# A change to a kernel

A Trainium2 kernel in raw Bass. Each change is traced through the code before it is run; then its result is given, and at the end why.

## The inputs

From the reference program:

~~~python
D_MODEL = 1024
BATCH = 1
SEQ = 256
DEPTH = 2
N_EVEN = (DEPTH + 1) // 2
N_ODD = DEPTH // 2
D_A = D_MODEL // 2
A_CONV = 3
D_B = D_MODEL // 2
POOL_WINDOWS = (2, 4, 8, 16)
POOL_GROUPS = len(POOL_WINDOWS)
POOL_GC = D_B // POOL_GROUPS
EV_IN = 3 * D_A + D_B
EV_MIX = D_A + D_B
D_C = D_MODEL // 2
HEAD_DIM = 64
H_C = D_C // HEAD_DIM
Q_BLOCK = 128
D_D = D_MODEL // 2
D_CONV = 31
OD_IN = 3 * D_C + H_C + 2 * D_D
OD_MIX = D_C + D_D
D_FF = int(math.ceil((8 * D_MODEL / 3) / 256) * 256)
ALPHA = (2.0 * DEPTH) ** 0.25
BETA = (8.0 * DEPTH) ** -0.25
LN_EPS = 1e-5
ATTN_HEADS = 8
ATTN_WIDTH = ATTN_HEADS * HEAD_DIM
GLA_HEADS = 4
GLA_DK = 64
GLA_DV = 128
GLA_K_WIDTH = GLA_HEADS * GLA_DK
GLA_V_WIDTH = GLA_HEADS * GLA_DV
GLA_GATE_RANK = 16
GLA_TAU = 16.0
GLA_CHUNK = 64
MIX_WIDTH = ATTN_WIDTH + GLA_V_WIDTH
IN_WIDTH = 3 * ATTN_WIDTH + 2 * GLA_K_WIDTH + 2 * GLA_V_WIDTH + GLA_GATE_RANK
D_FF_2 = -(-8 * D_MODEL // (3 * 256)) * 256
ROPE_THETA = 500000.0
def setup_inputs(seed=0):
    out = dict(first_inputs(seed))
    for name, value in second_inputs(seed + 1).items():
        if name != "x":
            out[name + "_2"] = value
    return out
def setup_inputs(seed=0):
    import zlib
    import numpy as np
    out = dict(_drawn_inputs(seed))
    spreads = {}
    factors = {'od_cn_b': 3.993}
    for name, (base, spread) in spreads.items():
        noise = np.random.default_rng([zlib.crc32(name.encode()), seed]).standard_normal(out[name].shape)
        drawn = base * np.exp(spread * noise) if base else spread * noise
        out[name] = __import__('jax').numpy.asarray(drawn.astype(out[name].dtype))
    for name, factor in factors.items():
        out[name] = (out[name] * factor).astype(out[name].dtype)
    return out
~~~

## The kernel

This version passes the check below. Parts that the changes do not touch are left out, as marked.

~~~python
from contextlib import ExitStack
import concourse.bass as bass
from concourse import mybir
ALU = mybir.AluOpType
ACT = mybir.ActivationFunctionType
AX_X = mybir.AxisListType.X
F32 = mybir.dt.float32
F32R = mybir.dt.float32r
I32 = mybir.dt.int32
P = 128
D = 1024
SEQ = 256
NT = SEQ // P
KD = D // P
CH = 512
D_FF = 2816
FC = 256
NC = D_FF // FC
KF = D_FF // P
HALF = D // 2
# ... lines 21 to 25 left out
HD = 64
# ... lines 27 to 41 left out
LAYERS = ("even", "odd", "hyb", "hyb")
# ... lines 43 to 45 left out
COLS = (EV_COLS, OD_COLS, HY_COLS, HY_COLS)
OD_F = 1536
# ... lines 48 to 53 stand in the diff
C_IDENT = 0
C_ONE = C_IDENT + P
# ... lines 56 to 60 left out
C_POOL = C_LEVEL + (len(LEVELS) - 1) * P
C_EYE = C_POOL + len(WINDOWS) * PAD
# ... lines 63 to 69 stand in the diff
LOOP = 3
MOVE_AFTER = {3: NC - 4, 7: NC - 3, 11: NC - 2, 13: NC - 1}
def shape_constants():
    import numpy as np
    c = np.zeros((P, N_CONST), np.float32)
# ... lines 75 to 90 left out
    for n, m in enumerate(LEVELS[1:]):
        blk = i // (2 * m)
        right = i // m % 2
# ... lines 94 to 97 left out
    c[:, C_EYE:C_EYE + 32] = np.tile(np.eye(32), (4, 1))
    return c
def tap_quads(taps):
    import numpy as np
    quads = np.zeros((4 * QUADS, HALF), np.float32)
# ... lines 103 to 108 stand in the diff
    def at(self, layer, i):
        return self.layers.index(layer) * self.per + i + 1
class Chain:
    def __init__(self, eng, sem):
        self.eng, self.sem, self.n = eng, sem, 0
# ... lines 114 to 119 left out
class Unit:
    def __init__(self, u, j=0):
        self.slot = u % N_W
        self.loads = u // N_W + j + 1
        self.n = u + N_W * j
        self.fresh = u < N_W
def blocks_kernel(nc, a, out):
    ctx = ExitStack()
    with ctx:
        top = [1280]
        def place(name, shape, dt, at=None):
            size = 4
            for n in shape[1:]:
                size *= n
            if at is None:
                at = top[0]
                top[0] += (size + 31) // 32 * 32
            return nc.alloc_sbuf_tensor_at(name, list(shape), dt, offset=at), at
        w_hi, _ = place("w_hi", [P, N_W, 2 * CH], F32R)
        w_lo, at_wl = place("w_lo", [P, N_W, 2 * CH], F32R)
        raw, _ = place("raw", [P, N_W, 2 * CH], F32, at_wl)
        x, _ = place("x", [P, NT, D], F32)
        a_hi, at_a = place("a_hi", [P, KD, SEQ], F32R)
        a_lo, _ = place("a_lo", [P, KD, SEQ], F32R)
        h_hi, at_h = place("h_hi", [P, KF, SEQ], F32R)
        h_lo, at_hl = place("h_lo", [P, KF, SEQ], F32R)
        rows, at_rows = place("rows", [P, 3, D], F32)
        nbuf, _ = place("nbuf", [P, D], F32)
        const, _ = place("const", [P, N_CONST], F32)
        pcol, _ = place("pcol", [P, 4, N_ROWS], F32)
        w_up, _ = place("w_up", [4 * RANK, 2, SEQ], F32)
        gate_w, _ = place("gate_w", [P, KD, 32 + GATES], F32R)
        low_w, _ = place("low_w", [P, KD, 2, 2, RANK], F32R)
        fbias, _ = place("fbias", [GATES, 1], F32)
        quads, _ = place("quads", [P, 2, QUADS, 4], F32)
        stat, _ = place("stat", [P, 160], F32)
        silu, at_s = place("silu", [P, 2, NT, FC], F32)
        glu, _ = place("glu", [P, 2, NT, FC], F32)
        turned, at_turned = place("turned", [P, LOOP, 4, 2, NT, 32], F32)
        moved, _ = place("moved", [P, LOOP, 4, 2 * NT, 32], F32)
        qk_moved, _ = place("qk_moved", [P, 4, 2, 4, NT, 32], F32)
# ... lines 161 to 167 stand in the diff
        def scratch(name, shape, slot):
            return place(name, shape, F32, int(at_m + 4096 * slot))[0]
        def late(name, shape, byte):
            return place(name, shape, F32, at_a + byte)[0]
        p_qk = scratch("p_qk", [P, NT, D], 0)
        qT, _ = place("qT", [P, 4, SEQ], F32, at_hl + Y_LO * SEQ * 4)
        kT, _ = place("kT", [P, 4, SEQ], F32, at_h)
        p_v = scratch("p_v", [P, NT, CH], 2)
        y_tok = scratch("y_tok", [P, NT, CH], 6)
        N_PROBS = 4
        probs = late("probs", [P, N_PROBS, 3 * P], 0)
        probsT = late("probsT", [P, 2, 3 * P], 6144)
        o_bias, _ = place("o_bias", [P, HEADS, 3 * P], F32, at_rows + 4 * D)
        cum_rows = nc.dram_tensor("cum_rows", (GATES, SEQ), F32, kind="Internal").ap()
        e_pc = scratch("e_pc", [P, NT, CH], 0)
        e_cT = scratch("e_cT", [P, 4, SEQ], 0)
        e_m = scratch("e_m", [P, 4, SEQ], 1)
        w_grp = scratch("w_grp", [P, 4, P], 4)
# ... lines 186 to 191 stand in the diff
        PADT = TAPS - 1
        o_d1 = scratch("o_d1", [P, NT, CH], 3)
        o_d2 = scratch("o_d2", [P, NT, CH], 4)
# ... lines 195 to 206 left out
        o_f, _ = place("o_f", [GATES, 4, SEQ], F32, at_s)
# ... lines 208 to 212 left out
        g_z, _ = place("g_z", [P, 2, SEQ], F32, at_s)
        g_e, _ = place("g_e", [P, 2, SEQ], F32, at_s + 2048)
        g_b, _ = place("g_b", [P, 2, SEQ], F32, at_s + 4096)
        g_lowT, _ = place("g_lowT", [4 * RANK, SEQ], F32, at_s + 6400)
        g_x = scratch("g_x", [P, 2, 2, SEQ], 6)
        g_att, _ = place("g_att", [P, 2 * GLA_H, P], F32, at_h + 4 * SEQ * 4)
        g_far, _ = place("g_far", [P, GLA_H, P], F32, at_hl + (Y_LO + 4) * SEQ * 4)
        ident = const[:, C_IDENT:C_IDENT + P]
# ... lines 221 to 238 left out
        ps = ctx.enter_context(nc.psum_tensor("ps", [P, 8, CH], F32))
        acc, tb = ps[:, 0:4, :], ps[:, 4:8, :]
        IN_BANK = ((0, 2), (1, 3))
# ... lines 242 to 270 left out
        def sem(name):
            return ctx.enter_context(nc.semaphore(name))
# ... lines 273 to 275 left out
        def stage(name, per, layers=None):
# ... lines 277 to 292 stand in the diff
            stage(n, NT, [k for k in bounds if not is_ln[k]]) for n in ("half_squared", "half_gained", "squared"))
        scaled = stage("scaled", NT, bounds)
        spread2 = stage("spread2", NT, [k for k in bounds if pre[k]])
        scaled2 = stage("scaled2", NT, [k for k in bounds if pre[k]])
# ... lines 297 to 303 stand in the diff
        o_gated, o_turned, o_padded = stage("o_gated", 3, [1]), stage("o_turned", 3, [1]), stage("o_padded", 1, [1])
        o_fsum, o_flow, o_fbiased, o_fcum = (stage(n, 1, [1]) for n in ("o_fsum", "o_flow", "o_fbiased", "o_fcum"))
        o_soft = stage("o_soft", 1, [1])
# ... lines 307 to 316 left out
        qk_squared, qk_in, q_joined = stage("qk_squared", 2, hyb), [sem(f"qk_in{s}") for s in range(2)], stage("q_joined", 1, hyb)
# ... lines 318 to 408 left out
        def right(ap, m):
# ... lines 410 to 412 left out
        def level_rows(h):
            return slice(GLA_DK * (h % 2), GLA_DK * (h % 2 + 1)), h // 2
        def kept_at(h, t):
# ... lines 416 to 434 stand in the diff
                for q in range(4):
                    k = slice(2 * q, 2 * q + 2)
                    load(Unit(unit0 + q, j), gate[:, k, c, :], up[:, k, c, :], True)
            def move(l, c):
                r = c % LOOP
                sp.wait_ge(h_turned.sem, h_turned.at(l, c))
                if c >= LOOP:
                    sp.wait_ge(h_low.sem, h_low.at(l, c - LOOP))
                elif l > 0:
                    sp.wait_ge(h_low.sem, h_low.at(l - 1, NC - 1))
# ... lines 445 to 448 left out
            def move_qk(l, part):
                sp.wait_ge(qk_squared.sem, qk_squared.at(l, part))
                for a in range(4):
                    for par in range(2):
                        sp.dma_start(qk_moved[64 * par:64 * (par + 1), a, part, :, :, :].rearrange("p b t j -> p (b t j)"),
                                     qk_square[32 * a:32 * (a + 1), par, :, part, :, :, :].rearrange("p u b t j -> p u (b t j)")
                                     ).then_inc(qk_in[part], 16)
# ... lines 456 to 474 stand in the diff
                    if LAYERS[l] == "hyb" and i in QK_MOVES:
# ... lines 476 to 485 left out
            for t in range(NT):
                for h in range(2):
                    half = slice(CH * h, CH * (h + 1))
                    sp.wait_ge(x_ready.sem, x_ready.at(NB - 1, 2 * t + h))
                    sp.dma_start(out[0, P * t:P * (t + 1), half], x[:, t, half]).then_inc(out_done, 16)
            sp.wait_ge(out_done, 16 * 2 * NT)
        @block.tensor
        def _(pe):
            def three_passes(bank, hi, lo, v, part, first, last):
                wh, wl = w_hi[:, v.slot, part], w_lo[:, v.slot, part]
                nc.tensor.matmul(ps[:, bank, :], hi, wh, start=first, stop=False)
                nc.tensor.matmul(ps[:, bank, :], hi, wl, start=False, stop=False)
                return nc.tensor.matmul(ps[:, bank, :], lo, wh, start=False, stop=last)
# ... lines 499 to 522 left out
            def channel_chunk(l, units, c, free_bank, hook):
                for half in range(2):
                    free_bank(c, half)
                for second in range(2):
                    for q, v in enumerate(units):
                        if not second:
                            pe.wait_ge(w_low, v.n + 1)
                        for half in range(2):
                            o = ps[:, in_bank(l, c)[half], SEQ * second:SEQ * (second + 1)]
                            b = 2 * half + second
                            for i in range(2):
                                k, part = 2 * q + i, slice(CH * i + P * b, CH * i + P * (b + 1))
                                wh, wl = w_hi[:, v.slot, part], w_lo[:, v.slot, part]
                                nc.tensor.matmul(o, wh, a_hi[:, k, :], start=(k == 0), stop=False)
                                nc.tensor.matmul(o, wl, a_hi[:, k, :], start=False, stop=False)
                                mm = nc.tensor.matmul(o, wh, a_lo[:, k, :], start=False, stop=(k == KD - 1))
                            if (second, q, half) == (1, 3, 0):
                                mm.then_inc(acc_done, 1)
                        if second:
                            mm.then_inc(w_used, 1)
                        if q % 2:
                            hook(c, 2 * second + q // 2)
            def spin(n):
# ... lines 546 to 590 stand in the diff
            def first_chunks(l, phase, u0, banks, free_bank, hook):
                kk = 2 * l + (phase == "C")
                for t in range(NT):
                    for c in range(2):
                        free_bank(c, t)
                        for q in range(4):
                            if c == 0 and q % 2 == 0:
                                pe.wait_ge(x_low.sem, x_low.at(kk, 2 * t + q // 2))
# ... lines 599 to 601 left out
                            pe.wait_ge(w_low, v.n + 1)
                            mm = in_unit(v, q, banks[c][t], t)
                            if t == 1:
                                mm.then_inc(w_used, 1)
                            elif q == 3:
                                mm.then_inc(acc_done, 1)
                            if t == 1:
                                hook(c, q)
            def out_units(l, units, t, halves=(0, 1)):
                for i in units:
# ... lines 612 to 614 left out
                    mm = rows_unit(Unit(U_B[l] + i), h_hi[:, k, :], h_lo[:, Y_LO + k, :], i == 0, i == KD - 1, (t,), halves)
# ... lines 616 to 619 left out
            def down(l):
# ... lines 621 to 627 left out
                for t in range(NT - final):
                    for k in range(joint, KF):
# ... lines 630 to 633 left out
                        mm = rows_unit(Unit(U_D[l] + k), h_hi[:, k, :], h_lo[:, k, :], False, k == KF - 1, (t,))
                        if t == 1:
                            mm.then_inc(w_used, 1)
                        elif k == KF - 1:
                            mm.then_inc(acc_done, 1)
                if final:
                    for h in range(2):
                        for k in range(joint, KF):
                            mm = rows_unit(Unit(U_D[l] + k), h_hi[:, k, :], h_lo[:, k, :], False, k == KF - 1, (1,), (h,))
                            if h:
# ... lines 644 to 655 stand in the diff
                    pe.wait_ge(x_ready.sem, x_ready.at(kk - 1, 2 * t + h))
                    for b in range(4):
                        for r in range(2):
                            group = slice(GROUP * r, GROUP * (r + 1))
                            tr = nc.tensor.transpose(tb[:, 2 * h + r, GROUP * b:GROUP * (b + 1)],
                                                     src[group, CH * h + P * b:CH * h + P * (b + 1)], ident[group, group])
                    tr.then_inc(x_turned.sem, 1)
            def turn_blocks(bank, src, col, st):
                for b in range(4):
                    for t in range(NT):
                        for r in range(2):
                            group, at = slice(GROUP * r, GROUP * (r + 1)), GROUP * (2 * b + t)
                            tr = nc.tensor.transpose(tb[:, bank + r, at:at + GROUP], src[group, t, col + P * b:col + P * (b + 1)],
                                                     ident[group, group])
                tr.then_inc(st.sem, 1)
            def turn_y_tile(t, src):
                for b in range(4):
                    for r in range(2):
                        group = slice(GROUP * r, GROUP * (r + 1))
                        tr = nc.tensor.transpose(tb[:, 2 * t + r, GROUP * b:GROUP * (b + 1)], src[group, P * b:P * (b + 1)],
                                                 ident[group, group])
                tr.then_inc(y_turned.sem, 1)
            def turn_tile(bank, src, st):
                for b in range(4):
                    tr = nc.tensor.transpose(ps[:, bank, P * b:P * (b + 1)], src[:, P * b:P * (b + 1)], ident)
                tr.then_inc(st.sem, 1)
            def forget_gates(bank, st):
                pe.wait_ge(tiny_done, 1)
                o = tb[0:32 + GATES, bank, 0:SEQ]
                for k in range(KD):
                    nc.tensor.matmul(o, gate_w[:, k, :], a_hi[:, k, :], start=(k == 0), stop=False)
                    mm = nc.tensor.matmul(o, gate_w[:, k, :], a_lo[:, k, :], start=False, stop=(k == KD - 1))
                mm.then_inc(st.sem, 1)
            def low_rank(l, bank, st):
                pe.wait_ge(tiny_done, 1)
                o = tb[0:2 * RANK, bank, 0:SEQ]
                for k in range(KD):
                    both = low_w[:, k, l - 2, :, :].rearrange("p s r -> p (s r)")
                    nc.tensor.matmul(o, both, a_hi[:, k, :], start=(k == 0), stop=False)
# ... lines 695 to 707 stand in the diff
                    pe.wait_ge(e_pooled.sem, e_pooled.at(0, 0))
                    pe.wait_ge(e_act.sem, e_act.at(0, 3))
                    pe.wait_ge(grp_in, 16)
                    for i in range(2):
                        for g in range(2 * i, 2 * i + 2):
                            mm = nc.tensor.matmul(tb[:, i, SEQ * (g % 2):SEQ * (g % 2 + 1)], w_grp[:, g, :], e_pool[:, g, :],
                                                  start=True, stop=True)
                        mm.then_inc(e_turned.sem, 1)
# ... lines 716 to 724 left out
            def odd_hook(c, q):
                if (c, q) == (0, 2):
                    forget_gates(2, o_fsum)
                if (c, q) == (2, 0):
                    pe.wait_ge(o_gated.sem, o_gated.at(1, 0))
                    for b in range(2):
                        for t in range(NT):
                            tr = nc.tensor.transpose(tb[:, 0, SEQ * b + P * t:SEQ * b + P * (t + 1)],
# ... lines 733 to 954 left out
            def turn_y(l, ready, first, tiles=range(NT)):
                src = g_o if ready is g_normed else o_tok if LAYERS[l] == "odd" else y_tok
                for t in tiles:
                    pe.wait_ge(ready.sem, ready.at(l, t))
                    if LAYERS[l] == "hyb":
                        turn_y_tile(t, src[:, t, :])
                    else:
                        turn_tile(4 + t, src[:, t, :], y_turned)
            for l in every:
# ... lines 964 to 971 stand in the diff
                if l == 0:
                    first_rows(hook)
                else:
                    first_chunks(l, "A", U_A[l], IN_BANK, free_in, hook)
# ... lines 976 to 999 left out
        def _(act):
            chain = Chain(act, act_step)
            fed = [0]
            def half_high(u, i):
# ... lines 1004 to 1013 stand in the diff
                    act.wait_ge(w_used, v.n - N_W + 1)
                nc.scalar.activation(w_hi[:, v.slot, :], raw[:, v.slot, :], ACT.Copy).then_inc(w_high, 1)
# ... lines 1016 to 1019 left out
            def x_split(kk, t):
                for h in range(2):
                    act.wait_ge(x_turned.sem, x_turned.at(kk, 2 * t + h))
                    nc.scalar.activation(as_groups(a_hi[:, 4 * h:4 * h + 4, P * t:P * (t + 1)]), by_group(2 * h),
                                         ACT.Copy).then_inc(x_high.sem, 1)
# ... lines 1025 to 1073 left out
            def chunk_out(l, c, t):
# ... lines 1075 to 1077 left out
                bank, f = acc[:, IN_BANK[c % 2][t], :], ACT.Copy
# ... lines 1079 to 1086 left out
                scale = -SCALE if (LAYERS[l], c) == ("hyb", 1) else 1.0
# ... lines 1088 to 1096 stand in the diff
                if c == 2:
                    for i in range(2):
# ... lines 1099 to 1104 stand in the diff
                                         scale=pcol[:, g, R_PSCALE:R_PSCALE + 1]).then_inc(e_high.sem, 1)
                for i in range(2):
                    act.wait_ge(e_dve.sem, e_dve.at(0, 2 + i))
                    nc.scalar.activation(h_hi[:, 2 * i:2 * i + 2, :], e_y[:, 2 * i:2 * i + 2, :], ACT.Copy).then_inc(e_high.sem, 1)
                feed(U_C[0])
                act.wait_ge(params_in, PARAMS)
                nc.scalar.activation(gate_w[:, :, 0:GATES], tiny_raw[:, :, 0:GATES], ACT.Copy)
                nc.scalar.activation(low_w[:, :, :, 0, :], tiny_raw[:, :, GATES:].rearrange("p k (l r) -> p k l r", l=2),
                                     ACT.Copy).then_inc(tiny_high, 1)
# ... lines 1114 to 1265 left out
            def split_y(l, which):
                for i in which:
                    b, t = y_part(l, i)
                    act.wait_ge(y_turned.sem, y_turned.at(l, i))
                    nc.scalar.activation(y_view(l, h_hi[:, b:b + 4, P * t:P * (t + 1)]), turned_y(l, t),
                                         ACT.Copy).then_inc(y_high.sem, 1)
            def silu_part(l, c, r, t):
# ... lines 1273 to 1275 left out
                nc.scalar.activation(silu[:, FFN_BUF[r], t, :], ps[:, ffn_bank(c, r, t), 0:FC], ACT.Silu).then_inc(silu_done, 1)
            def ffn_split(l, c, r, n):
                act.wait_ge(moved_in[r], n)
# ... lines 1279 to 1294 stand in the diff
                order = [(0, 0), (1, 0), (0, 1), (1, 1)] if l else [(0, 0), (0, 1), (1, 0), (1, 1)]
                order += [(c, t) for c in range(2, NA[l]) for t in range(NT)]
                for c, t in order:
# ... lines 1298 to 1303 left out
                    if l == 0 and (c, t) == (0, 1):
                        act.dma_start(const[:, C_POOL:N_CONST], a["shape_consts"][:, C_POOL:N_CONST]).then_inc(const_in, 16)
# ... lines 1306 to 1359 left out
        def _(dve):
# ... lines 1361 to 1363 left out
            def low(v):
                dve.wait_ge(w_high, v.n + 1)
                V.tensor_tensor(w_lo[:, v.slot, :], raw[:, v.slot, :], w_hi[:, v.slot, :].bitcast(F32), ALU.subtract).then_inc(w_low, 1)
# ... lines 1367 to 1370 left out
            def half_low(u, i):
                if i:
                    dve.wait_ge(w_high, u + 1)
                elif u:
                    dve.wait_ge(left_high, u)
                else:
                    dve.wait_ge(first_high, 1)
# ... lines 1378 to 1388 stand in the diff
                    part = slice(4 * h, 4 * h + 4), slice(P * t, P * (t + 1))
                    V.tensor_tensor(as_groups(a_lo[:, part[0], part[1]]), by_group(2 * h),
                                    as_groups(a_hi[:, part[0], part[1]].bitcast(F32)), ALU.subtract).then_inc(x_low.sem, 1)
            def boundary(k, t, first=0, second=0):
                l, ffn = divmod(k, 2)
                xt = x[:, t, :]
                dve.wait_ge(rows_in, rows_at(k))
                if (k, t) == (NB - 1, 1):
                    dve.wait_ge(half_squared.sem, half_squared.at(k, t))
                else:
# ... lines 1399 to 1404 stand in the diff
                            chain.step(ins)
# ... lines 1406 to 1421 left out
                    for h in range(2):
                        part = slice(CH * h, CH * (h + 1))
# ... lines 1424 to 1454 left out
                else:
# ... lines 1456 to 1465 left out
                    for h in range(2):
                        part = slice(CH * h, CH * (h + 1))
                        if t == 0:
                            V.tensor_scalar(nbuf[:, part], nbuf[:, part], rstd2[:, t:t + 1], None, ALU.mult).then_inc(x_ready.sem, 1)
# ... lines 1470 to 1481 left out
            def even_step(c):
                if c == 1:
                    for i in range(2):
                        dve.wait_ge(e_act.sem, e_act.at(0, i))
# ... lines 1486 to 1491 stand in the diff
                            w = pcol[:, b, R_EVCONV + 2 - tap:R_EVCONV + 3 - tap]
# ... lines 1493 to 1497 left out
                if c == 2:
# ... lines 1499 to 1507 left out
                    chain.step(V.tensor_tensor(e_sA[:, 2:4, 7:W], e_sB[:, 2:4, 7:W], e_sB[:, 2:4, 3:W - 4], ALU.add))
                    chain.settle()
                    chain.step(V.tensor_tensor(e_sB[:, 3, 15:W], e_sA[:, 3, 15:W], e_sA[:, 3, 7:W - 8], ALU.add))
                    chain.settle()
                    dve.wait_ge(const_in, 16 * 2)
                    sums = (e_sA, e_sB, e_sA, e_sB)
                    for g in range(4):
                        chain.step(V.tensor_tensor(e_edge[:, g, :], sums[g][:, g, PAD:2 * PAD],
                                                   const[:, C_POOL + PAD * g:C_POOL + PAD * (g + 1)], ALU.mult))
                        chain.step(V.scalar_tensor_tensor(e_pool[:, g, :], sums[g][:, g, PAD:], 1.0 / WINDOWS[g], e_u[:, g, PAD:],
                                                          ALU.mult, ALU.subtract))
                    chain.settle()
                    V.tensor_tensor(e_pool[:, :, 0:PAD], e_edge[:, :, :], e_u[:, :, PAD:2 * PAD], ALU.subtract).then_inc(e_pooled.sem, 1)
            def even_rest():
                for g in range(4):
                    dve.wait_ge(e_high.sem, e_high.at(0, 1 + 2 * (g // 2)))
                    V.scalar_tensor_tensor(h_lo[:, Y_LO + 4 + g, :], tb[:, g // 2, SEQ * (g % 2):SEQ * (g % 2 + 1)],
                                           pcol[:, g, R_PSCALE:R_PSCALE + 1], h_hi[:, 4 + g, :].bitcast(F32),
                                           ALU.mult, ALU.subtract).then_inc(e_low.sem, 1)
# ... lines 1527 to 1546 left out
            def convolve(n):
                for _ in range(min(n, len(taps))):
                    k, b = taps.pop(0)
                    w, src = pcol[:, b, R_DW + k:R_DW + k + 1], o_pad[:, b, k:k + SEQ]
# ... lines 1551 to 1559 left out
            def gate(t):
# ... lines 1561 to 1566 left out
                for i in range(2):
                    part = slice(P * (2 + i), P * (3 + i))
                    four = [u[:, t, part].rearrange("p (g c) -> p g c", g=4).unsqueeze(2).broadcast_to([P, 4, 4, 32])
                            for u in (o_d1, o_d2)]
                    done(V.tensor_tensor(o_rep[i][:, t, :, :, :], four[0], four[1], ALU.mult))
            def odd_step(c, end):
                if c == 1:
                    dve.wait_ge(quads_in, 16)
                    dve.wait_ge(const_in, 16 * 2)
                    eye = const[:, C_EYE:C_EYE + 32].unsqueeze(1).broadcast_to([P, 4 * QUADS, 32])
                    for i in range(2):
                        V.tensor_tensor(o_w[i][:, :, :, :].rearrange("p q g c -> p (q g) c"), eye,
                                        quads[:, i, :, :].rearrange("p q g -> p (q g)").unsqueeze(2).broadcast_to([P, 4 * QUADS, 32]),
                                        ALU.mult).then_inc(o_built.sem, 1)
                    for t in range(NT):
# ... lines 1582 to 1584 left out
                        if t == 0:
                            dve.wait_ge(o_flow.sem, o_flow.at(1, 0))
                            V.tensor_tensor(o_f[:, 0, :], tb[0:GATES, 2, 0:SEQ], o_f[:, 0, :], ALU.add).then_inc(o_fbiased.sem, 1)
                    dve.wait_ge(o_soft.sem, o_soft.at(1, 0))
                    chain.step(V.scalar_tensor_tensor(o_f[:, 0, :], o_f[:, 0, :], 0.0, o_f[:, 3, :], ALU.min, ALU.subtract))
                    chain.settle()
                    dve.wait_ge(const_in, 16 * 3)
                    ones = const[0:GATES, C_ONE:C_ONE + 1].broadcast_to([GATES, SEQ])
                    V.tensor_tensor_scan(o_f[:, 1, :], ones, o_f[:, 0, :], 0.0, ALU.mult, ALU.add).then_inc(o_fcum.sem, 1)
                    dve.wait_ge(o_turned.sem, o_turned.at(1, 0))
                    dve.wait_ge(o_gated.sem, o_gated.at(1, 2))
# ... lines 1596 to 1799 left out
            def split_y(l, which):
                for i in which:
                    b, t = y_part(l, i)
                    tok = slice(P * t, P * (t + 1))
# ... lines 1804 to 1817 left out
            def ffn_split(l, c, r):
                dve.wait_ge(h_high.sem, c + h_high.at(l, 0))
                hi, lo = (u[:, :, :].rearrange("p (c b) (t a j) -> p c (b t) a j", b=2, t=NT, a=4)[:, c, :, :, :]
                          for u in (h_hi, h_lo))
                src = moved[:, r, :, :, :].rearrange("p a f j -> p f a j")
                V.tensor_tensor(lo, src, hi.bitcast(F32), ALU.subtract).then_inc(h_low.sem, 1)
            V.memset(nbuf[:, 0:P + SEQ], 0.0).then_inc(blank_set, 1)
# ... lines 1825 to 1839 stand in the diff
                if l:
# ... lines 1841 to 1958 left out
def kernel(**inputs):
    import concourse.bacc as bacc
    import numpy as np
    from concourse.bass_utils import run_bass_kernel_spmd
    nc = bacc.Bacc("TRN2", target_bir_lowering=False, num_devices=1, dynamic_dma_scratch_size=1024)
# ... lines 1964 to 1969 stand in the diff
    result = run_bass_kernel_spmd(nc, [arrays], core_ids=[0])
    return result.results[0]["out"]
~~~

## The check

Each version is built for the chip and then run in the instruction-level simulator with its race detector on. The run must end, and the outputs must be finite and agree with the reference within bounds. A version can fail by a data race, a semaphore race, a deadlock, NaN or inf, wrong values, a read of memory that it has not written, or a refusal by the build. The simulator fills memory that was never written with NaN and refuses most reads of bytes that still belong to an earlier tile. The race detector takes semaphore waits and drains, with what follows from them, as order. Queue order serves between TensorE's matmuls and transposes, except in the row-tile case below; on another engine it does not order a compute instruction's write after an earlier compute instruction's read, whatever the distance. It also counts as data races, when nothing orders them, two engines on one PSUM bank and 32-partition quadrant, reads included; two matmuls from different row tiles of one tiling mode into one bank and quadrant; and two Pool instructions in which different Q7 cores both read or both write the same 16 partitions, the cores being counted from each operand's start partition. A wait on an engine's compute instruction covers its earlier compute instructions. Most reads of SBUF or PSUM bytes last written under another tensor's name are refused, padding included.

## Change 1, to the kernel above

~~~diff
--- before.py
+++ after.py
@@ -48,6 +48,7 @@
 HY_LOW = 3072
 GROUP = P // 2
 GATES = 8
+COLS_AT = (1, 2, 3, 3, 4, 4, 5, 5)
 TINY = {1: (0, GATES), 2: (GATES, RANK), 3: (GATES + RANK, RANK)}
 TINY_W = GATES + 2 * RANK
 LEVELS = (128, 64, 32, 16, 8, 4, 2, 1)
@@ -63,7 +64,6 @@
 N_CONST = C_EYE + 32
 R_EVCONV, R_PSCALE, R_DW, R_DWB, R_CNG, R_CNB, R_GLAB = 0, 3, 4, 35, 36, 37, 38
 N_ROWS = 39
-PROW = 16 * 7
 PARAMS = 16 * 11
 N_W = 12
 HALVED = 3
@@ -103,6 +103,14 @@
     quads[:TAPS] = taps
     quads = quads.reshape(QUADS, 4, 4, 4, 32).transpose(1, 4, 2, 0, 3)
     return np.ascontiguousarray(quads.reshape(P, 4, 4 * QUADS)[:, 2:].reshape(P, 2 * 4 * QUADS))
+def x_columns(x):
+    import numpy as np
+    return np.ascontiguousarray(x.T.reshape(KD, P, SEQ).transpose(1, 0, 2))
+def param_columns(arrays):
+    import numpy as np
+    rows = np.concatenate([arrays[n].reshape(-1, HALF) for n in (
+        "ev_conv_w", "ev_pool_scale", "od_dw_w", "od_dw_b", "od_cn_g", "od_cn_b", "gla_b_gate_2")])
+    return np.ascontiguousarray(rows.reshape(N_ROWS, 4, P).transpose(2, 1, 0))
 class Stage:
     def __init__(self, sem, per, layers):
         self.sem, self.per, self.layers = sem, per, layers
@@ -161,7 +169,6 @@
         qk_square, _ = place("qk_square", [P, 2, 2, 2, 4, NT, 32], F32, at_turned)
         assert top[0] <= nc.SBUF_PARTITION_SIZE_BYTES, top[0]
         tiny_raw, _ = place("tiny_raw", [P, KD, TINY_W], F32, at_s)
-        prow, _ = place("prow", [N_ROWS, HALF], F32, at_s + 4096)
         squares, _ = place("squares", [P, D], F32, at_s)
         Y_LO = KF - KD
         at_m = at_h + KD * SEQ * 4
@@ -186,6 +193,7 @@
         e_sB = scratch("e_sB", [P, 4, PAD + SEQ], 4.5)
         e_pool = scratch("e_pool", [P, 4, SEQ], 5.75)
         e_y = scratch("e_y", [P, 4, SEQ], 0)
+        x_cols = scratch("x_cols", [P, KD, SEQ], 2)
         e_u, _ = place("e_u", [P, 4, PAD + SEQ], F32, at_h)
         e_sA, _ = place("e_sA", [P, 4, PAD + SEQ], F32, at_hl + Y_LO * SEQ * 4)
         e_edge, _ = place("e_edge", [P, 4, PAD], F32, at_hl + (Y_LO + 5) * SEQ * 4)
@@ -277,16 +285,18 @@
             return Stage(sem(name), per, every if layers is None else layers)
         raw_in = [sem(f"raw_in{i}") for i in range(N_W)]
         x_in = [[sem(f"x_in{t}_{h}") for h in range(2)] for t in range(NT)]
-        const_in, prow_in, params_in, rows_in, out_done = sem("const_in"), sem("prow_in"), sem("params_in"), sem("rows_in"), sem("out_done")
+        const_in, pcol_in, params_in, rows_in, out_done = sem("const_in"), sem("pcol_in"), sem("params_in"), sem("rows_in"), sem("out_done")
         w_high, w_low, w_used = sem("w_high"), sem("w_low"), sem("w_used")
         left_in = [sem(f"left_in{u}") for u in range(HALVED)]
+        cols_in = [sem(f"cols_in{u}") for u in range(4)]
+        cols_high, cols_low = sem("cols_high"), sem("cols_low")
         first_high, left_high, left_low, grp_in, blank_set = sem("first_high"), sem("left_high"), sem("left_low"), sem("grp_in"), sem("blank_set")
         acc_done, last_half = sem("acc_done"), sem("last_half")
         a_out = sem("a_out")
         silu_done, glu_done = sem("silu_done"), sem("glu_done")
         h_turned, h_high, h_low = stage("h_turned", NC), stage("h_high", NC), stage("h_low", NC)
         bounds = list(range(NB))
-        x_turned, x_high, x_low = (stage(n, 4, bounds) for n in ("x_turned", "x_high", "x_low"))
+        x_turned, x_high, x_low = (stage(n, 4, bounds[1:]) for n in ("x_turned", "x_high", "x_low"))
         acc_read = stage("acc_read", NT, bounds)
         spread = stage("spread", NT, [k for k in bounds if is_ln[k]])
         half_squared, half_gained, squared = (
@@ -297,7 +307,7 @@
         x_sum = stage("x_sum", NT, [k for k in bounds if pre[k]])
         x_ready = stage("x_ready", 2 * NT, bounds)
         act_step, dve_step, pool_step = sem("act_step"), sem("dve_step"), sem("pool_step")
-        set_up, tiny_high, params_turned, params_out = sem("set_up"), sem("tiny_high"), sem("params_turned"), sem("params_out")
+        set_up, tiny_high = sem("set_up"), sem("tiny_high")
         tiny_done = sem("tiny_done")
         e_turned, e_act, e_dve = stage("e_turned", 3, [0]), stage("e_act", 4, [0]), stage("e_dve", 4, [0])
         e_pooled, e_high, e_low = stage("e_pooled", 1, [0]), stage("e_high", 6, [0]), stage("e_low", 6, [0])
@@ -416,19 +426,14 @@
             return 4 * (h % 2) + 2 * (h // 2) + t
         def far_at(h):
             return 2 * (h % 2) + h // 2
-        prow_rows = (
-            (R_EVCONV, a["ev_conv_w"][0]), (R_PSCALE, a["ev_pool_scale"]), (R_DW, a["od_dw_w"][0]), (R_DWB, a["od_dw_b"]),
-            (R_CNG, a["od_cn_g"]), (R_CNB, a["od_cn_b"]), (R_GLAB, a["gla_b_gate_2"].rearrange("(o l) n -> o (l n)", o=1)))
         block = ctx.enter_context(nc.Block())
         @block.sync
         def _(sp):
-            def load(v, left, right, split, whole=True, between=None):
+            def load(v, left, right, split, whole=True):
                 if not v.fresh:
                     sp.wait_ge(w_used, v.n - N_W + 1)
                 dst = raw[:, v.slot, :].rearrange("p (i h n) -> p i h n", i=2, h=2) if split else raw[:, v.slot, :]
                 sp.dma_start(dst[:, :, 0, :] if split else dst[:, 0:CH], left).then_inc(raw_in[v.slot] if whole else left_in[v.slot], 16)
-                if between:
-                    between()
                 sp.dma_start(dst[:, :, 1, :] if split else dst[:, CH:2 * CH], right).then_inc(raw_in[v.slot], 16)
             def ffn_chunk(l, c, j, unit0):
                 gate, up = w_ffn(l)
@@ -456,19 +461,23 @@
             def load_x(t, h):
                 half = slice(CH * h, CH * (h + 1))
                 sp.dma_start(x[:, t, half], a["x"][0, P * t:P * (t + 1), half]).then_inc(x_in[t][h], 16)
-            load_x(0, 0)
+            def load_cols(u):
+                k = slice(2 * u, 2 * u + 2)
+                sp.dma_start(x_cols[:, k, :], a["x_cols"][:, k, :]).then_inc(cols_in[u], 16)
             for l in every:
                 win = w_in(l).rearrange("(k p) n -> k p n", p=P)
                 for c, col in enumerate(COLS[l]):
                     for q in range(4):
                         load(Unit(U_A[l] + 4 * c + q), win[2 * q, :, col:col + CH], win[2 * q + 1, :, col:col + CH], False,
-                             l > 0 or c > 0 or q >= HALVED, (lambda: load_x(1, 0)) if (l, c, q) == (0, 0, 0) else None)
-                        if (l, c, q) == (0, 0, 1):
-                            load_x(0, 1)
-                            load_x(1, 1)
+                             l > 0 or c > 0 or q >= HALVED)
+                        if (l, c) == (0, 0) and q < HALVED:
+                            load_cols(q + 1)
                         if (l, c, q) == (0, 0, 3):
-                            for row, src in prow_rows:
-                                sp.dma_start(prow[row:row + src.shape[0], :], src).then_inc(prow_in, 16)
+                            sp.dma_start(pcol[:, :, :], a["param_cols"]).then_inc(pcol_in, 16)
+                        if (l, c, q) == (0, 2, 3):
+                            for t in range(NT):
+                                for h in range(2):
+                                    load_x(t, h)
                 wo = w_out(l).rearrange("(k p) n -> k p n", p=P)
                 for i, k in enumerate(out_order(l)):
                     load(Unit(U_B[l] + i), wo[k, :, 0:CH], wo[k, :, CH:D], False)
@@ -546,45 +555,35 @@
                 pe.wait_ge(blank_set, 1)
                 for _ in range(n):
                     nc.tensor.matmul(acc[:, 3, 0:SEQ], nbuf[:, 0:P], nbuf[:, P:P + SEQ], start=True, stop=True)
-            def half_unit(q, i, t):
-                pe.wait_ge(w_low if i else left_low, q + 1)
-                tok, k = slice(P * t, P * (t + 1)), 2 * q + i
-                return three_passes(IN_BANK[0][t], a_hi[:, k, tok], a_lo[:, k, tok], Unit(q), slice(CH * i, CH * (i + 1)),
-                                    k == 0, False)
-            def first_passes():
-                hi, lo, wh, wl = a_hi[:, 0, 0:P], a_lo[:, 0, 0:P], w_hi[:, 0, 0:CH], w_lo[:, 0, 0:CH]
-                bank = ps[:, IN_BANK[0][0], :]
-                pe.wait_ge(first_high, 1)
-                pe.wait_ge(x_high.sem, 1)
-                nc.tensor.matmul(bank, hi, wh, start=True, stop=False)
-                pe.wait_ge(left_low, 1)
-                nc.tensor.matmul(bank, hi, wl, start=False, stop=False)
-                pe.wait_ge(x_low.sem, 1)
-                nc.tensor.matmul(bank, lo, wh, start=False, stop=False)
+            def half_unit(u, i):
+                k, part = 2 * u + i, slice(CH * i, CH * (i + 1))
+                hi, lo = ([s[:, k, P * t:P * (t + 1)] for t in range(NT)] for s in (a_hi, a_lo))
+                wh, wl = w_hi[:, u, part], w_lo[:, u, part]
+                bank = [ps[:, IN_BANK[0][t], :] for t in range(NT)]
+                if i:
+                    pe.wait_ge(w_high, u + 1)
+                elif u:
+                    pe.wait_ge(left_high, u)
+                else:
+                    pe.wait_ge(first_high, 1)
+                pe.wait_ge(cols_high, COLS_AT[k])
+                for t in range(NT):
+                    nc.tensor.matmul(bank[t], hi[t], wh, start=(k == 0), stop=False)
+                pe.wait_ge(w_low if i else left_low, u + 1)
+                for t in range(NT):
+                    nc.tensor.matmul(bank[t], hi[t], wl, start=False, stop=False)
+                pe.wait_ge(cols_low, COLS_AT[k])
+                for t in range(NT):
+                    mm = nc.tensor.matmul(bank[t], lo[t], wh, start=False, stop=False)
+                return mm
             def first_rows(hook):
-                spin(3)
-                turn_half(0, 0)
-                spin(2)
-                turn_half(1, 0)
-                first_passes()
-                pe.wait_ge(x_low.sem, 2)
-                half_unit(0, 0, 1)
-                half_unit(0, 1, 0)
-                half_unit(0, 1, 1).then_inc(w_used, 1)
-                half_unit(1, 0, 0)
-                half_unit(1, 0, 1)
-                turn_half(0, 1)
-                half_unit(1, 1, 0)
-                turn_half(1, 1)
-                half_unit(1, 1, 1).then_inc(w_used, 1)
-                pe.wait_ge(x_low.sem, 3)
-                half_unit(2, 0, 0)
-                pe.wait_ge(x_low.sem, 4)
-                half_unit(2, 0, 1)
-                half_unit(2, 1, 0)
-                half_unit(2, 1, 1).then_inc(w_used, 1)
+                spin(7)
+                for u in range(HALVED):
+                    half_unit(u, 0)
+                    half_unit(u, 1).then_inc(w_used, 1)
                 v = Unit(3)
                 pe.wait_ge(w_low, v.n + 1)
+                pe.wait_ge(cols_low, COLS_AT[KD - 1])
                 in_unit(v, 3, IN_BANK[0][0], 0).then_inc(acc_done, 1)
                 in_unit(v, 3, IN_BANK[0][1], 1).then_inc(w_used, 1)
                 hook(0, 3)
@@ -644,12 +643,6 @@
                                 mm.then_inc(w_used, 1)
                         if h == 0:
                             mm.then_inc(last_half, 1)
-            def turn_half(t, h):
-                pe.wait_ge(const_in, 16)
-                pe.wait_ge(x_in[t][h], 16)
-                for b in range(4):
-                    tr = nc.tensor.transpose(tb[:, 2 * h + t, P * b:P * (b + 1)], x[:, t, CH * h + P * b:CH * h + P * (b + 1)], ident)
-                tr.then_inc(x_turned.sem, 1)
             def turn_x(kk, t):
                 src = nbuf[:, :] if pre[kk - 1] else x[:, t, :]
                 for h in range(2):
@@ -695,13 +688,8 @@
                     mm = nc.tensor.matmul(o, both, a_lo[:, k, :], start=False, stop=(k == KD - 1))
                 mm.then_inc(st.sem, 1)
             def even_hook(c, q):
-                if (c, q) == (1, 3):
-                    pe.wait_ge(prow_in, PROW)
-                    for b in range(4):
-                        tr = nc.tensor.transpose(tb[:, 3, N_ROWS * b:N_ROWS * (b + 1)], prow[:, P * b:P * (b + 1)],
-                                                 ident[0:N_ROWS, 0:N_ROWS])
-                    tr.then_inc(params_turned, 1)
                 if (c, q) == (2, 0):
+                    pe.wait_ge(const_in, 16)
                     pe.wait_ge(a_out, out_at(0, 0, 1))
                     turn_blocks(0, e_pc, 0, e_turned)
                 if (c, q) == (3, 2):
@@ -964,8 +952,8 @@
                 hook = {"even": even_hook, "odd": odd_hook, "hyb": hyb_hook(l)}[LAYERS[l]]
                 def free_in(c, t):
                     if (l, c) == (0, 3):
-                        pe.wait_ge(params_out, 1)
-                    elif c >= 2:
+                        return
+                    if c >= 2:
                         pe.wait_ge(a_out, out_at(l, c - 2, t))
                     elif l > 0:
                         pe.wait_ge(acc_read.sem, acc_read.at(2 * l - 1, t))
@@ -1004,10 +992,9 @@
                 act.wait_ge(raw_in[u] if i else left_in[u], 16)
                 cols = slice(CH * i, CH * (i + 1))
                 nc.scalar.activation(w_hi[:, u, cols], raw[:, u, cols], ACT.Copy).then_inc(w_high if i else left_high, 1)
-            def first_split(t, h):
-                act.wait_ge(x_turned.sem, 2 * h + t + 1)
-                nc.scalar.activation(a_hi[:, 4 * h:4 * h + 4, P * t:P * (t + 1)],
-                                     tb[:, 2 * h + t, :].rearrange("p (b n) -> p b n", b=4), ACT.Copy).then_inc(x_high.sem, 1)
+            def cols_split(first, last):
+                act.wait_ge(cols_in[first // 2], 16)
+                nc.scalar.activation(a_hi[:, first:last, :], x_cols[:, first:last, :], ACT.Copy).then_inc(cols_high, 1)
             def high(v):
                 act.wait_ge(raw_in[v.slot], v.loads * 32 - (16 if v.slot < HALVED else 0))
                 if not v.fresh:
@@ -1088,9 +1075,6 @@
                 nc.scalar.activation(dst, bank, f, scale=scale).then_inc(a_out, 1)
             def even_step(c):
                 if c == 1:
-                    act.wait_ge(params_turned, 1)
-                    nc.scalar.activation(pcol[:, :, :], tb[:, 3, 0:4 * N_ROWS].rearrange("p (b r) -> p b r", b=4),
-                                         ACT.Copy).then_inc(params_out, 1)
                     act.wait_ge(e_turned.sem, e_turned.at(0, 0))
                     for i in range(2):
                         nc.scalar.activation(in_blocks(e_cT[:, 2 * i:2 * i + 2, :]), blocks(0, i), ACT.Copy).then_inc(e_act.sem, 1)
@@ -1099,6 +1083,7 @@
                         tile_done(act, i, 0, "A", 2)
                         nc.scalar.activation(e_u[:, 2 * i:2 * i + 2, PAD:], by_block(in_bank(0, 2)[i]), ACT.Copy).then_inc(e_act.sem, 1)
             def even_rest():
+                act.wait_ge(pcol_in, 16)
                 for g in range(4):
                     act.wait_ge(e_turned.sem, e_turned.at(0, 1 + g // 2))
                     nc.scalar.activation(h_hi[:, 4 + g, :], tb[:, g // 2, SEQ * (g % 2):SEQ * (g % 2 + 1)], ACT.Copy,
@@ -1279,16 +1264,18 @@
                 dst = h_hi[:, :, :].rearrange("p (c b) (t a j) -> p c (b t) a j", b=2, t=NT, a=4)[:, c, :, :, :]
                 src = moved[:, r, :, :, :].rearrange("p a f j -> p f a j")
                 nc.scalar.activation(dst, src, ACT.Copy).then_inc(h_high.sem, 1)
+            act.dma_start(x_cols[:, 0:2, :], a["x_cols"][:, 0:2, :]).then_inc(cols_in[0], 16)
             act.dma_start(ident, a["shape_consts"][:, C_IDENT:C_IDENT + P]).then_inc(const_in, 16)
-            first_split(0, 0)
-            first_split(1, 0)
+            cols_split(0, 1)
+            cols_split(1, 2)
             half_high(0, 1)
             half_high(1, 0)
+            cols_split(2, 4)
             half_high(1, 1)
-            first_split(0, 1)
             half_high(2, 0)
-            first_split(1, 1)
+            cols_split(4, 6)
             half_high(2, 1)
+            cols_split(6, 8)
             fed[0] = HALVED
             feed(8)
             for l in every:
@@ -1378,11 +1365,10 @@
                 cols = slice(CH * i, CH * (i + 1))
                 V.tensor_tensor(w_lo[:, u, cols], raw[:, u, cols], w_hi[:, u, cols].bitcast(F32),
                                 ALU.subtract).then_inc(w_low if i else left_low, 1)
-            def first_split(t, h):
-                dve.wait_ge(x_high.sem, 2 * h + t + 1)
-                part = slice(4 * h, 4 * h + 4), slice(P * t, P * (t + 1))
-                V.tensor_tensor(a_lo[:, part[0], part[1]], tb[:, 2 * h + t, :].rearrange("p (b n) -> p b n", b=4),
-                                a_hi[:, part[0], part[1]].bitcast(F32), ALU.subtract).then_inc(x_low.sem, 1)
+            def cols_split(first, last):
+                dve.wait_ge(cols_high, COLS_AT[first])
+                V.tensor_tensor(a_lo[:, first:last, :], x_cols[:, first:last, :], a_hi[:, first:last, :].bitcast(F32),
+                                ALU.subtract).then_inc(cols_low, 1)
             def x_split(kk, t):
                 for h in range(2):
                     dve.wait_ge(x_high.sem, x_high.at(kk, 2 * t + h))
@@ -1399,6 +1385,8 @@
                     tile_done(dve, t, l, "D" if ffn else "B")
                 if is_ln[k]:
                     for h in range(2):
+                        if k == 0:
+                            dve.wait_ge(x_in[t][h], 16)
                         xh = x[:, t, CH * h:CH * (h + 1)]
                         ins = V.scalar_tensor_tensor(xh, xh, ALPHA, acc[:, 2 * t + h, :], ALU.mult, ALU.add)
                         if h == 0:
@@ -1486,6 +1474,7 @@
                         tile_done(dve, i, 0, "A", 1)
                         V.tensor_tensor(e_m[:, 2 * i:2 * i + 2, :], by_block(in_bank(0, 1)[i]), e_cT[:, 2 * i:2 * i + 2, :], ALU.mult).then_inc(e_dve.sem, 1)
                     dve.wait_ge(e_dve.sem, e_dve.at(0, 1))
+                    dve.wait_ge(pcol_in, 16)
                     for tap in range(3):
                         chain.settle()
                         for b in range(4):
@@ -1825,15 +1814,16 @@
             dve.wait_ge(left_in[0], 16)
             V.tensor_copy(w_hi[:, 0, 0:CH], raw[:, 0, 0:CH]).then_inc(first_high, 1)
             half_low(0, 0)
-            first_split(0, 0)
-            first_split(1, 0)
+            cols_split(0, 1)
             half_low(0, 1)
+            cols_split(1, 2)
             half_low(1, 0)
+            cols_split(2, 4)
             half_low(1, 1)
-            first_split(0, 1)
             half_low(2, 0)
-            first_split(1, 1)
+            cols_split(4, 6)
             half_low(2, 1)
+            cols_split(6, 8)
             fed[0] = HALVED
             feed(8)
             for l in every:
@@ -1964,6 +1954,8 @@
     arrays = {name: np.ascontiguousarray(inputs[name]) for name in INPUTS}
     arrays["shape_consts"] = shape_constants()
     arrays["dw_quads"] = tap_quads(arrays["od_dw_w"][0])
+    arrays["x_cols"] = x_columns(arrays["x"][0])
+    arrays["param_cols"] = param_columns(arrays)
     aps = {name: nc.dram_tensor(name, v.shape, mybir.dt.from_np(v.dtype), kind="ExternalInput").ap() for name, v in arrays.items()}
     out = nc.dram_tensor("out", (1, SEQ, D), F32, kind="ExternalOutput").ap()
     blocks_kernel(nc, aps, out)
~~~

### Trace

1. The diff, hunk by hunk.
- Constants: `COLS_AT` is new and `PROW` goes.
- Host: `x_columns` and `param_columns` build two new DRAM inputs.
- SBUF: `prow` goes, `x_cols` is added at scratch slot 2.
- Semaphores: `pcol_in`, `cols_in[4]`, `cols_high` and `cols_low` are added; `prow_in`, `params_turned` and `params_out` go. `x_turned`, `x_high` and `x_low` now run over `bounds[1:]`.
- SP: column loads, one `pcol` load, and `load_x` moved to (0,2,3).
- PE: `half_unit` and `first_rows` are rewritten, `turn_half` goes, `even_hook` loses the `prow` transposes and gains a `const_in` wait, and `free_in` returns at (0,3).
- ACT and DVE: `cols_split` replaces `first_split`; `pcol_in` waits are added.
- DVE: `boundary(0)` waits for `x_in`.

2. Host layouts. `x.T.reshape(8,128,256).transpose(1,0,2)` gives x_cols[p,k,s] = x[s,128k+p]. The old transposes put block 4h+b of tile t into `a_hi[:, 4h+b, P*t:]`, the same mapping. `param_columns` stacks 3+1+31+1+1+1+1 = 39 rows in the order of the R_ constants, and `transpose(2,1,0)` gives [128,4,39] with pcol[p,b,r] = rows[r,128b+p], as the old PE path did.

3. Does `x_cols` overlap live bytes? With at_m = at_h+8192, it spans at_h+16384 to 24576. In layer 0, `e_pc`/`e_cT`/`e_y` take slot 0, `e_m` slot 1, `w_grp` begins at slot 4 (at_h+24576), `e_u` ends at at_h+4352, and `e_sA` starts at at_h+22528+14336. The `h_hi` blocks written before the FFN end at at_h+8192. No overlap. Later writers of those bytes follow the `cols_low` waits through PE and the layer's chain.

4. Column counts. ACT raises `cols_high` to 1, 2, 3, 4, 5 for splits (0,1), (1,2), (2,4), (4,6), (6,8). `COLS_AT[0,1,2,4,6]` = 1, 2, 3, 4, 5. `cols_in[first // 2]` picks 0, 0, 1, 2, 3; ACT issues load 0 and SP issues 1 to 3 at q = 0, 1, 2. Each has its own semaphore and a wait of 16.

5. `half_unit` counts. For u=0, i=0 the wait is `first_high` 1; u=1 waits `left_high` 1, raised by `half_high(1, 0)`; u=2 waits 2. The right halves wait `w_high` u+1, and the low parts `left_low` or `w_low` u+1. ACT waits only on DMAs here, DVE on ACT, PE on both, so there is no cycle. Last trip: k=5 waits 4, then unit 3 waits `cols_low` 5 for blocks 6 and 7. Banks 0 and 2 each start only at k=0, so interleaving them clears nothing.

6. Renumbered x stages. The kk=0 increments are all removed (`turn_half` and both `first_split`), and kk=1 now maps to 1..4. Printed waits use kk ≥ 1, since layer 0 phase A takes `first_rows`. A hidden `.at(0, …)` cannot be ruled out, but none is printed.

7. Does the bare `return` at (0,3) expose a bank? If chunk 3 used banks 1 and 3, `free_in` would hold no wait for DVE's `e_m` read of chunk 1. The removed wait `params_out` preceded the ACT `e_cT` copies, which precede that read, so it never protected it. What it did protect was tb bank 3, the old `pcol` transpose target. Hence chunk 3 of layer 0 evidently lies in upper banks, though `in_bank` is left out. With neither x nor parameter transposes there, nothing occupies them.

8. `pcol` readers. DVE waits `pcol_in` before the first tap, and ACT waits it at the head of `even_rest`; the single load brings it to 16. Later DVE and ACT readers come after these waits on the same engines.

9. `x` readers. `boundary(0)` waits `x_in[t][h]` before `xh` is read. The loads precede the out-projection units on SP, and SP's waits need `w_used` from chunks already fed, so nothing circular appears.

10. `const_in`. Its producers: ACT issues the `ident` load first (+16), then the `C_POOL` load (+16) under `if l == 0 and (c, t) == (0, 1)`; a third brings it to 48. Formerly PE waited `const_in` 16 in `turn_half(0, 0)`, before any matmul. ACT reached the (0,1) iteration only after `x_turned` and `acc_done`, both downstream of that wait. So the second load was issued after the wait for 16 had passed.

11. Now the wait is `if (c, q) == (2, 0): pe.wait_ge(const_in, 16)`. Can the `C_POOL` load be in flight then? By chunk 2, `free_in` has waited `out_at(0, 0, t)` for both tiles, so ACT has finished or is inside iteration (0,1), where it issues that load. Nothing printed makes ACT wait for the PE hook first; the later `a_out` wait in the hook runs the other way.

12. Does anything put the `ident` load's completion before the second load's increments? ACT no longer waits for a PE transpose, `cols_split` waits only `cols_in`, and chunk 0 needs `ident` nowhere. Lines 1298 to 1303 are left out, but the old chain made a `const_in` wait there needless. Both loads are on the ACT queue, and the Trainium skill's DMA page says completion is not FIFO per issuing engine, and that two DMAs in flight on one semaphore can fill each other's count. So 16 can be met in part by `C_POOL` increments while `ident` is incomplete.

13. The consequence: a wait for 16 with two unordered sources of 16. `turn_blocks(0, e_pc, 0, e_turned)` right after it reads `ident`, so in principle that read is unordered too, but the ambiguous wait comes first. DVE's `16 * 2` needs both loads in full and is unaffected.

14. Weighing. Layouts, counts, banks and space close. The moved `const_in` wait lost the order that kept it before the second load, whichever load lands first in practice. The forecast is a semaphore race on `const_in` at hook (2,0); the remaining doubt is a hidden ACT wait, or a detector that sees only the landing order.

Verdict before the run: it fails with a semaphore race (chance of passing: 13 in 100).

### Result

The version failed with a semaphore race.

~~~text
SemaphoreRace: PE (I-1781) waits for semaphore $116 const_in >= 16, which can be met by Activation (I-7555) (incremented it to 16) and also by Activation (I-7590) (incremented it to 32): on hardware the wait may pass after either.
~~~

## Trying a fix

Steps 10 to 12 found this. PE (I-1781) is the hook's wait for `const_in` 16; I-7555 is the `ident` load, I-7590 the `C_POOL` load raising it to 32. ACT must wait for the first before issuing the second, which restores the lost order.

~~~diff
--- before.py
+++ after.py
@@ -1290,4 +1290,5 @@
                         feed(U_A[l] + N_W + 2)
                     if l == 0 and (c, t) == (0, 1):
+                        act.wait_ge(const_in, 16)
                         act.dma_start(const[:, C_POOL:N_CONST], a["shape_consts"][:, C_POOL:N_CONST]).then_inc(const_in, 16)
                         act.dma_start(w_grp[:, :, :], a["ev_pool_w"][0].rearrange("g c d -> c g d")).then_inc(grp_in, 16)
~~~

The second load's increments now follow the full count of the first, so PE's wait for 16 has one possible source, and ACT's own wait precedes every other one. No count or byte changes, and the `ident` load depends on nothing later, so no cycle arises. The third, unprinted load likely follows the second already, since DVE waits for 32. What remains is a second race hidden by the first, perhaps around the bare `return` in `free_in`. Chance of passing: 87 in 100.

The patched version passed the check.

The run confirms that, with ACT's wait in place, the check finds no other source for PE's count; the patched version was not run on a chip. It cures the fault and forbids the two loads to be in flight together, as the order before the change did. "ACT must wait" is too strong: a PE wait for `16 * 2`, the count DVE uses, would likely serve too. The forecast's order for the third load rests on left-out lines.

## Why change 1 failed

The deciding rule is on the Trainium skill's DMA page: completion is not FIFO per issuing engine, so while two loads share a semaphore in flight, a count of 16 out of their 32 does not tell which load has landed. Before the change, `first_split` on ACT waited for `x_turned`, raised only after `turn_half` had passed its own wait. The change removed both and put PE's wait in hook (2, 0), which ACT does not await before it issues the `C_POOL` load. On a chip `turn_blocks` could therefore read an incomplete `ident`; how often is not known.

The trace in hindsight. Steps 10 to 12 decided it. Step 10 has one false phrase: the old wait stood "before any matmul", but `first_rows` ran `spin(3)`, whose matmuls came before `turn_half(0, 0)`. The argument stands, since `x_turned` still followed the wait.

Step 7 rested on the left-out `in_bank`; the absence of a reported conflict in the patched version supports its conclusion. Step 6 left a hidden `.at(0, …)` open, and the patched version was built and passed. Step 12 left lines 1298 to 1303 open; the message settles that no ACT wait there ordered the two loads.

To carry over. When a change removes or moves the wait that separated two DMA increments of one semaphore, check whether the later DMA's increments are still ordered after the wait for the earlier count, or after the increments which that wait counts, as ACT's wait in the patch orders them. If they are ordered after neither, the threshold no longer identifies the first load.
